# A change to a kernel

A Trainium2 kernel in Tile. Each change is traced through the code before it is run; then its result is given, and at the end why.

## The inputs

From the reference program:

~~~python
D_MODEL = 1024
BATCH = 1
SEQ = 256
DEPTH = 1
HEAD_DIM = 64
BRANCH_W = D_MODEL // 4
N_BRANCH = 4
N_HEADS = BRANCH_W // HEAD_DIM
SC_K = 3
SB_BLOCK = 128
SSM_GROUPS = 2
SSM_STATE = 64
SSM_CONV_K = 4
SSM_CHUNK = 256
SSM_CONV_DIM = BRANCH_W + 2 * SSM_GROUPS * SSM_STATE
MOBA_BLOCK = 256
MOBA_TOPK = 3
MOBA_QCHUNK = 128
SEQ_MULTIPLE = 256
FFN_HIDDEN = ((8 * D_MODEL + 3 * 256 - 1) // (3 * 256)) * 256
RMS_EPS = 1e-6
W_A_IN = 3 * BRANCH_W
W_B_IN = 3 * BRANCH_W
W_C_IN = BRANCH_W + SSM_CONV_DIM + N_HEADS
W_D_IN = 3 * BRANCH_W
W_G_IN = N_BRANCH * D_MODEL
IN_SPLITS = [W_A_IN, W_A_IN + W_B_IN, W_A_IN + W_B_IN + W_C_IN,
             W_A_IN + W_B_IN + W_C_IN + W_D_IN]
N_IN = W_A_IN + W_B_IN + W_C_IN + W_D_IN + W_G_IN
DEPTH_2 = 2
N_MIXERS = 2
RET_HEADS = 4
RET_QK_DIM = D_MODEL // RET_HEADS
RET_V_DIM = 2 * RET_QK_DIM
RET_QK_WIDTH = RET_HEADS * RET_QK_DIM
RET_V_WIDTH = RET_HEADS * RET_V_DIM
RET_IN_WIDTH = 2 * RET_QK_WIDTH + 2 * RET_V_WIDTH
def setup_inputs(seed=0):
    out = dict(first_inputs(seed))
    for name, value in second_inputs(seed + 1).items():
        if name != "x":
            out[name + "_2"] = value
    return out
def setup_inputs(seed=0):
    import zlib
    import numpy as np
    out = dict(_drawn_inputs(seed))
    spreads = {}
    factors = {}
    for name, (base, spread) in spreads.items():
        noise = np.random.default_rng([zlib.crc32(name.encode()), seed]).standard_normal(out[name].shape)
        drawn = base * np.exp(spread * noise) if base else spread * noise
        out[name] = __import__('jax').numpy.asarray(drawn.astype(out[name].dtype))
    for name, factor in factors.items():
        out[name] = (out[name] * factor).astype(out[name].dtype)
    return out
~~~

## The kernel

This version passes the check below. Parts that the changes do not touch are left out, as marked.

~~~python
from contextlib import ExitStack
import numpy as np
import concourse.bass as bass
import concourse.tile as tile
from concourse import mybir
from concourse._compat import with_exitstack
F32 = mybir.dt.float32
F32R = mybir.dt.float32r
I32 = mybir.dt.int32
AF = mybir.ActivationFunctionType
ALU = mybir.AluOpType
AX = mybir.AxisListType
P = 128
D = 1024
S = 256
KD = 8
FF = 2816
NFF = FF // P
E = 8
FE = 3584
NFE = FE // P
UN = 2048
UE = 42
EPS = 1e-6
NEG = -1.0e30
C_N1, C_N2, C_FG, C_MIX0, C_MIX1, C_FFN0, C_FFN1 = (8 * i for i in range(7))
C_SNG = 56
C_CA = 58
C_SCW = 64
C_SCB = 80
C_SD = 84
C_GN = 86
C_DTB = 102
C_ALOG = 106
C_RDL = 110
C_SMALL = 118
NCOL = 118 + 8 * 4 + 8 * 8
O_ID = 0
O_TLT = 128
O_IOTA = 256
O_BEF = 384
O_IO8 = 512
O_MD = 520
O_MS = 904
O_TLE = 1288
O_TGE = 1544
NCST = 1672
H_F2 = 2 * 134 + 1
@with_exitstack
def kernel_body(
    ctx: ExitStack,
    tc: tile.TileContext,
    xT_d: bass.AP,
    ws_d: bass.AP,
    cols_d: bass.AP,
    cst_d: bass.AP,
    rot_d: bass.AP,
    fnorm_d: bass.AP,
    out: bass.AP,
    stop: str = "",
    dbg: dict | None = None,
):
    nc = tc.nc
    NU = ws_d.shape[0]
    WB = 4
    HP = 300
    ZB = 1
    HU = UN // 2
    NRAW, R2N, R3N, R4N = 6, 4, 2, 1
    const = ctx.enter_context(tc.tile_pool(name="const", bufs=1))
    rawp = ctx.enter_context(tc.tile_pool(name="rawp", bufs=NRAW))
    wp = ctx.enter_context(tc.tile_pool(name="wp", bufs=WB))
    psp = ctx.enter_context(tc.tile_pool(name="psp", bufs=2, space=bass.MemoryType.PSUM))
    ctx.enter_context(tc.manual_schedule(engines={mybir.EngineType.PE, mybir.EngineType.SP}))
    def dump(name, ap):
        if dbg and name in dbg:
            nc.gpsimd.dma_start(dbg[name], ap.bitcast(F32) if ap.dtype != F32 else ap)
    raw = []
    wq = []
    nf = [0]
    def fetch(pool):
        if nf[0] < NU:
            t = pool.tile([P, UN], F32, tag="raw", name="raw")
            for h in range(2 if nf[0] == 0 else 1):
                n = HU if nf[0] == 0 else UN
                nc.sync.dma_start(t[:, h * n:(h + 1) * n], ws_d[nf[0]][:, h * n:(h + 1) * n])
                if nf[0] == 0 and h == 0:
                    for k in range(2, KD, 2):
                        nc.sync.dma_start(xT[:, k:k + 2], xT_d[:, k:k + 2])
            raw.append((t, pool))
            nf[0] += 1
    def more_room(name, n):
        pool = ctx.enter_context(tc.tile_pool(name=name, bufs=n))
        for _ in range(n):
            fetch(pool)
    half_ = [0, 0]
    def split(scales=None):
        if not raw or (half_[1] == H_F2 and scales is None):
            return
        half_[1] += 1
        r = raw[0][0][:, half_[0] * HU:(half_[0] + 1) * HU]
        wh = wp.tile([P, HU], F32R, tag="wh", name="wh")
        wl = wp.tile([P, HU], F32R, tag="wl", name="wl")
        if scales is None:
            nc.scalar.activation(out=wh, in_=r, func=AF.Copy)
            nc.vector.tensor_tensor(out=wl, in0=r, in1=wh.bitcast(F32), op=ALU.subtract)
        else:
            for t in range(2):
                o = slice(t * 512, t * 512 + 512)
                nc.scalar.activation(out=wh[:, o], in_=r[:, o], func=AF.Copy, scale=scales[:, t:t + 1])
                nc.vector.scalar_tensor_tensor(out=wl[:, o], in0=r[:, o], scalar=scales[:, t:t + 1],
                                               in1=wh[:, o].bitcast(F32), op0=ALU.mult, op1=ALU.subtract)
        wq.append((wh, wl))
        if half_[0]:
            fetch(raw.pop(0)[1])
        half_[0] ^= 1
    side = []
    def beside(gen, wait=1):
        side.append([wait, gen])
    def advance(item):
        try:
            item[0] = next(item[1]) or 1
        except StopIteration:
            side.remove(item)
    def finish_side():
        while side:
            for item in list(side):
                advance(item)
    def chain(*gens):
        for g in gens:
            yield from g()
    def half(ahead=True):
        for item in list(side):
            item[0] -= 1
            if item[0] <= 0:
                advance(item)
        if ahead:
            split()
        return wq.pop(0)
    def bank(tag="mm", shape=(P, 2, S)):
        return psp.tile(list(shape), F32, tag=tag, name=tag, bufs={"mm": 4, "sd": 2, "dn": 2}[tag])
    mm = nc.tensor.matmul
    def mm3T(ps, u, b, xh, xl, start, stop):
        wh, wl = u
        c = slice(b * P, (b + 1) * P)
        mm(ps, wh[:, c], xh, start=start, stop=False)
        mm(ps, wh[:, c], xl, start=False, stop=False)
        mm(ps, wl[:, c], xh, start=False, stop=stop)
    def unitT(xh, xl):
        ps = bank()
        for cb in range(2):
            u = half()
            for k in range(KD):
                mm3T(ps[:, cb], u, k, xh[:, k], xl[:, k], k == 0, k == KD - 1)
        return ps
    def unit_late(xh, xl, late=2):
        ps = [bank("mm", (P, S)) for _ in range(2)]
        us = []
        for cb in range(2):
            us.append(half())
            for k in range(KD - late):
                mm3T(ps[cb], us[cb], k, xh[:, k], xl[:, k], k == 0, False)
        for cb in range(2):
            for k in range(KD - late, KD):
                mm3T(ps[cb], us[cb], k, xh[:, k], xl[:, k], False, k == KD - 1)
        return ps
    def stripX(xh, xl, mid=None):
        pss = [bank("mm", (P, 512)) for _ in range(2)]
        for h in range(4):
            wh, wl = half()
            for t in range(2):
                ts_ = slice(t * P, (t + 1) * P)
                for kk in range(2):
                    k = 2 * h + kk
                    c = slice(kk * 512, (kk + 1) * 512)
                    mm(pss[t], xh[:, k, ts_], wh[:, c], start=k == 0, stop=False)
                    mm(pss[t], xl[:, k, ts_], wh[:, c], start=False, stop=False)
                    mm(pss[t], xh[:, k, ts_], wl[:, c], start=False, stop=k == KD - 1)
            if h == 1 and mid is not None:
                mid()
        return pss
    def bc2(ap):
        return ap.unsqueeze(1).to_broadcast([P, 2, S])
    xT = const.tile([P, KD, S], F32, name="xT")
    cols = const.tile([P, NCOL], F32, name="cols")
    cst = const.tile([P, O_MD], F32, name="cst")
    sm = ctx.enter_context(tc.tile_pool(name="sm", bufs=2))
    pd1 = ExitStack()
    D1 = pd1.enter_context(tc.tile_pool(name="D1", bufs=1))
    pa = ExitStack()
    A = pa.enter_context(tc.tile_pool(name="A", bufs=1))
    pm = ExitStack()
    M = pm.enter_context(tc.tile_pool(name="M", bufs=1))
    cstA = M.tile([P, NCST - O_MD], F32, name="cstA")
    nc.sync.dma_start(cols, cols_d)
    nc.sync.dma_start(xT[:, 0:2], xT_d[:, 0:2])
    for _ in range(2):
        fetch(rawp)
    nc.sync.dma_start(cst, cst_d[:, 0:O_MD])
    nc.sync.dma_start(cstA, cst_d[:, O_MD:NCST])
    for _ in range(NRAW - 2):
        fetch(rawp)
    ident = cst[:, O_ID:O_ID + P]
    tlt = cst[:, O_TLT:O_TLT + P]
    iota1 = cst[:, O_IOTA:O_IOTA + P]
    io8 = cst[:, O_IO8:O_IO8 + 8]
    before = cst[:, O_BEF:O_BEF + 2 * E * E].rearrange("p (a e f) -> p a e f", a=2, e=E)
    mdiag, mstrict, tle, tge = (cstA[:, o - O_MD:o - O_MD + n] for o, n in
                                ((O_MD, 384), (O_MS, 384), (O_TLE, 256), (O_TGE, P)))
    ones = const.tile([P, P], F32, name="ones")
    nc.vector.memset(ones, 1.0)
    def col(c, n=1):
        return cols[:, c:c + n]
    xh = const.tile([P, KD, S], F32R, name="xh")
    xl = const.tile([P, KD, S], F32R, name="xl")
    ss = const.tile([P, S], F32, name="ss")
    ss2 = D1.tile([P, S], F32, name="ss2")
    rrow2 = D1.tile([P, S], F32, name="rrow2")
    rcol = const.tile([P, 2], F32, name="rcol")
    rcol2 = const.tile([P, 2], F32, name="rcol2")
    gmix = const.tile([P, KD], F32, name="gmix")
    lg = const.tile([P, 8], F32, name="lg")
    def rsqrt(dst, var, n, scale):
        v, a = (sm.tile([P, n], F32, tag=f"rs{i}_{n}", name=f"rs{i}") for i in range(2))
        h = sm.tile([P, n], I32, tag=f"rsh_{n}", name="rsh")
        nc.vector.tensor_scalar(out=v, in0=var, scalar1=scale, scalar2=EPS, op0=ALU.mult, op1=ALU.add)
        nc.vector.tensor_scalar(out=h, in0=v.bitcast(I32), scalar1=1, scalar2=None, op0=ALU.logical_shift_right)
        y = sm.tile([P, n], F32, tag=f"rsy_{n}", name="rsy")
        nc.vector.tensor_scalar(out=y.bitcast(I32), in0=h, scalar1=-1.0, scalar2=float(0x5F3759DF), op0=ALU.mult, op1=ALU.add)
        for i in range(3):
            nc.vector.scalar_tensor_tensor(out=a, in0=y, scalar=-0.5, in1=y, op0=ALU.mult, op1=ALU.mult)
            nc.vector.tensor_tensor(out=a, in0=a, in1=v, op=ALU.mult)
            nc.vector.scalar_tensor_tensor(out=dst if i == 2 else y, in0=a, scalar=1.5, in1=y, op0=ALU.add, op1=ALU.mult)
    def log1p_exp(x, n):
        e, u, l, d, m = (sm.tile([P, n], F32, tag=f"sp{i}_{n}", name=f"sp{i}", bufs=1) for i in range(5))
# ... lines 236 to 238 left out
        nc.scalar.activation(out=l, in_=u, func=AF.Ln)
        nc.vector.tensor_scalar(out=d, in0=u, scalar1=-1.0, scalar2=None, op0=ALU.add)
        nc.vector.tensor_scalar(out=m, in0=d, scalar1=0.0, scalar2=None, op0=ALU.is_equal)
        nc.vector.tensor_tensor(out=d, in0=d, in1=m, op=ALU.add)
        nc.vector.reciprocal(out=d, in_=d)
        nc.vector.tensor_tensor(out=l, in0=l, in1=d, op=ALU.mult)
        nc.vector.tensor_tensor(out=l, in0=l, in1=m, op=ALU.add)
        nc.vector.tensor_tensor(out=l, in0=l, in1=e, op=ALU.mult)
        return l
    def colsum(ssum):
        ps = bank("sd", (P, 2, 2))
        for t in range(2):
            mm(ps[:, t], ssum[:, t * P:(t + 1) * P], ones[:, 0:2], start=True, stop=True)
        return ps[:, :, 0]
    def rms_col(dst, ssum):
        rsqrt(dst, colsum(ssum), 2, 1.0 / D)
    def to_row(srcs):
        ps = bank("sd", (P, len(srcs) * P))
        for i, c in enumerate(srcs):
            dg = sm.tile([P, P], F32, tag="dg", name="dg")
            nc.vector.tensor_scalar(out=dg, in0=ident, scalar1=c, scalar2=None, op0=ALU.mult)
            mm(ps[:, i * P:(i + 1) * P], ones, dg, start=True, stop=True)
        return ps
    def rms_row(dst, c):
        nc.vector.tensor_copy(out=dst, in_=to_row([c[:, 0:1], c[:, 1:2]]))
    def resplit(c, n, gcol, ssum=None, first=False):
        for j in range(c, c + n):
            g = gcol[:, j:j + 1]
            nc.scalar.activation(out=xh[:, j], in_=xT[:, j], func=AF.Copy, scale=g)
            nc.vector.scalar_tensor_tensor(out=xl[:, j], in0=xT[:, j], scalar=g, in1=xh[:, j].bitcast(F32),
                                           op0=ALU.mult, op1=ALU.subtract)
        if ssum is not None:
            sumsq(c, n, ssum, first)
    def sumsq(c, n, ssum, first, scale=None):
        for j in range(c, c + n):
            kw = {} if scale is None else {"scale": scale[:, j:j + 1]}
            if first and j == c:
                nc.scalar.activation(out=ssum, in_=xT[:, j], func=AF.Square, **kw)
            else:
                sq = sm.tile([P, S], F32, tag="sq", name="sq")
                nc.scalar.activation(out=sq, in_=xT[:, j], func=AF.Square, **kw)
                eng = nc.vector if j == KD - 1 else nc.gpsimd
                eng.tensor_tensor(out=ssum, in0=ssum, in1=sq, op=ALU.add)
    resplit(0, 2, col(C_N1, 8))
    split()
    for c in range(2, KD, 2):
        resplit(c, 2, col(C_N1, 8))
    for _ in range(WB - 2):
        split()
    sumsq(0, KD, ss, True)
    with pa:
        rrow = A.tile([P, S], F32, name="rrow")
        y4 = [(A.tile([P, 2, S], F32R, name=f"y{i}h"), A.tile([P, 2, S], F32R, name=f"y{i}l")) for i in range(4)]
        gate = A.tile([P, 4, 4, S], F32, name="gate")
        def evT(ps, name, out_ap=None):
            t = M.tile([P, 2, S], F32, name=name) if out_ap is None else out_ap
            nc.vector.tensor_tensor(out=t, in0=ps, in1=bc2(rrow), op=ALU.mult)
            return t
        def hilo(dst, j, src):
            h, l = dst
            nc.scalar.activation(out=h[:, j], in_=src, func=AF.Copy)
            nc.vector.tensor_tensor(out=l[:, j], in0=src, in1=h[:, j].bitcast(F32), op=ALU.subtract)
        xbc = M.tile([P, 2, 3 + S], F32, name="xbc")
        xc = M.tile([P, 4, S], F32, name="xc")
        cx = M.tile([P, 2, 2 + S], F32, name="cx")
        nc.gpsimd.memset(xbc[:, :, 0:3], 0.0)
        nc.gpsimd.memset(cx[:, :, 0:2], 0.0)
        wdt = M.tile([P, KD, 4], F32, name="wdt")
        nc.gpsimd.tensor_tensor(out=wdt, in0=col(C_SMALL, 32).rearrange("p (k c) -> p k c", c=4),
                                in1=col(C_N1, 8).unsqueeze(2).to_broadcast([P, KD, 4]), op=ALU.mult)
        tnegT = M.tile([P, 256], F32, name="tnegT")
        nc.gpsimd.tensor_scalar(out=tnegT, in0=tle, scalar1=-NEG, scalar2=NEG, op0=ALU.mult, op1=ALU.add)
        dtx = M.tile([P, 16], F32, name="dtx")
        scr = xT.rearrange("p a b -> p (a b)")
        T01 = ((0, slice(0, P)), (1, slice(P, 384)))
        def moba(j, qT, kT, vb):
# ... lines 315 to 320 left out
            p = M.tile([P, 2, 384], F32, tag="t3a", name="mb_p")
            mx = sm.tile([P, 2, 2], F32, tag="mb_m", name="mb_m")
            l = sm.tile([P, 2, 2], F32, tag="mb_l", name="mb_l")
# ... lines 324 to 341 left out
            pT = M.tile([P, 2, 384], F32, tag="t3b", name="mb_pT")
# ... lines 343 to 351 left out
        def av(j, w, vb, vo, dst):
            ps = bank("sd", (P, S))
            for e in range(2):
                o = slice(64 * e, 64 * e + 64)
                vc = slice(vo + j * P + 64 * e, vo + j * P + 64 * e + 64)
                mm(ps[o, 0:S], vb[:, 0, vc], w[:, e, 0:S], start=True, stop=False)
                mm(ps[o, P:S], vb[:, 1, vc], w[:, e, S:384], start=False, stop=True)
            hilo(dst, j, ps)
        def stick(j, qT, kT, vb):
            z = M.tile([P, 2, 384], F32, tag="t3a", name="sb_z")
            a = M.tile([P, 2, 384], F32, tag="t3b", name="sb_a")
# ... lines 363 to 384 left out
        def dt_proj():
            ps = bank("dn", (P, 2, 4))
            for t in range(2):
                for k in range(KD):
                    mm(ps[:, t], xT[:, k, t * P:(t + 1) * P], wdt[:, k], start=k == 0, stop=k == KD - 1)
            for t in range(2):
                nc.vector.scalar_tensor_tensor(out=dtx[:, 4 * t:4 * t + 4], in0=ps[:, t], scalar=rcol[:, t:t + 1],
                                               in1=col(C_DTB, 4), op0=ALU.mult, op1=ALU.add)
            nc.vector.tensor_copy(out=dtx[:, 8:16], in_=col(C_RDL, 8))
        def tap(dst, src, w):
            t = M.tile([P, S], F32, tag="tap", name="tap", bufs=2)
            nc.scalar.activation(out=t, in_=src, func=AF.Copy, scale=col(w))
            nc.gpsimd.tensor_tensor(out=dst, in0=dst, in1=t, op=ALU.add)
        def conv_s(b0):
            for b in (b0, b0 + 1):
                w = C_SCW + 4 * b
                nc.scalar.activation(out=xc[:, b], in_=xbc[:, b - b0, 3:3 + S], func=AF.Identity, scale=col(w + 3),
                                     bias=col(C_SCB + b))
                for i in range(3):
                    tap(xc[:, b], xbc[:, b - b0, i:i + S], w + i)
        def ssd(zT):
            lp = log1p_exp(dtx, 16)
            dt = M.tile([P, 2, 4], F32, name="dt")
            adt = M.tile([P, 2, 4], F32, name="adt")
            ea = sm.tile([P, 4], F32, tag="ea", name="ea", bufs=1)
# ... lines 410 to 416 left out
            adb = M.tile([P, 4, 2, P], F32, tag="s4", name="adb")
# ... lines 418 to 421 left out
            acs = M.tile([P, 2, 4], F32, name="acs")
# ... lines 423 to 470 left out
            s4 = M.tile([P, 4, S], F32, tag="s4", name="s4")
            yg, sq = s4[:, 0:2], s4[:, 2:4]
            for g in range(2):
                nc.vector.scalar_tensor_tensor(out=yg[:, g], in0=xc[:, g], scalar=col(C_SD + g), in1=ps[:, g],
                                               op0=ALU.mult, op1=ALU.add)
            nc.vector.tensor_tensor(out=yg, in0=yg, in1=zT, op=ALU.mult)
            nc.scalar.activation(out=sq, in_=yg, func=AF.Square)
            yield 2
            ps = bank("dn", (P, 4, 2))
            for g in range(2):
                for t in range(2):
                    mm(ps[:, 2 * g + t], sq[:, g, t * P:(t + 1) * P], ones[:, 0:2], start=True, stop=True)
            rg = sm.tile([P, 4], F32, tag="rg", name="rg", bufs=1)
            rsqrt(rg, ps[:, :, 0], 4, 1.0 / P)
# ... lines 485 to 491 left out
        def conva(bg):
            cv = M.tile([P, 2, S], F32, tag="xa", name="cv")
            for j in range(2):
                w = C_CA + 3 * j
                nc.gpsimd.tensor_scalar(out=cv[:, j], in0=cx[:, j, 2:2 + S], scalar1=col(w + 2), scalar2=None, op0=ALU.mult)
                for i in range(2):
                    tap(cv[:, j], cx[:, j, i:i + S], w + i)
            nc.gpsimd.tensor_tensor(out=cv, in0=cv, in1=bg, op=ALU.mult)
            for j in range(2):
                hilo(y4[0], j, cv[:, j])
# ... lines 502 to 507 left out
        vbd = M.tile([P, 2, 512], F32, name="vbd")
# ... lines 509 to 531 left out
        for i, n in enumerate(("ya", "yb", "yc", "yd")):
            dump(n, y4[i][0])
        pm.close()
        if stop == "A":
            return
        nc.sync.dma_start(xT, xT_d)
        B = pa.enter_context(tc.tile_pool(name="B", bufs=2))
        mh = B.tile([P, KD, S], F32R, name="mh", bufs=1)
        ml = B.tile([P, KD, S], F32R, name="ml", bufs=1)
        def branch(c, gt):
            u = half()
            tt = []
            for ip in range(2):
# ... lines 545 to 549 left out
                t = B.tile([P, 2, S], F32, tag=f"bt{ip}", name=f"bt{ip}")
                nc.vector.tensor_tensor(out=t, in0=ps, in1=gt[:, 2 * ip:2 * ip + 2], op=ALU.mult)
                tt.append(t)
            eng = nc.vector if c == KD - 1 else nc.gpsimd
            eng.tensor_tensor(out=tt[0], in0=tt[0], in1=tt[1], op=ALU.add)
            eng.tensor_tensor(out=tt[1][:, 0], in0=tt[0][:, 0], in1=tt[0][:, 1], op=ALU.add)
# ... lines 556 to 559 left out
        for c in range(4, KD, 2):
            gg = []
            for _ in range(2):
                g = B.tile([P, 4, S], F32, tag="gate2", name="gate2")
                for h in range(2):
                    ps = unitT(xh, xl)
                    nc.vector.tensor_tensor(out=g[:, 2 * h:2 * h + 2], in0=ps, in1=bc2(rrow), op=ALU.mult)
                    nc.scalar.activation(out=g[:, 2 * h:2 * h + 2], in_=g[:, 2 * h:2 * h + 2], func=AF.Sigmoid)
                gg.append(g)
            for i in range(2):
                branch(c + i, gg[i])
        for cc in range(4):
            c = 2 * cc
            if cc:
                pj = unitT(mh, ml)
                pj = [pj[:, 0], pj[:, 1]]
            else:
                pj = unit_late(mh, ml)
            for j in range(2):
                nc.vector.tensor_tensor(out=xT[:, c + j], in0=xT[:, c + j], in1=pj[j], op=ALU.add)
            resplit(c, 2, col(C_N2, 8), ss, c == 0)
        dump("x1", xT)
    if stop == "B":
        pd1.close()
        return
    def ffn(after):
        with ExitStack() as pf:
            H = pf.enter_context(tc.tile_pool(name="H", bufs=1))
            T = pf.enter_context(tc.tile_pool(name="T", bufs=2))
            rrow = H.tile([P, S], F32, name="rrow")
            hh = H.tile([P, NFF, S], F32R, name="hh")
            hl = H.tile([P, NFF, S], F32R, name="hl")
            def act(j, ps):
                t = T.tile([P, 2, S], F32, tag="t", name="t")
                nc.vector.tensor_tensor(out=t, in0=ps, in1=bc2(rrow), op=ALU.mult)
                s = T.tile([P, S], F32, tag="s", name="s")
                nc.scalar.activation(out=s, in_=t[:, 0], func=AF.Silu)
                eng = nc.vector if j == NFF - 1 else nc.gpsimd
                eng.tensor_tensor(out=s, in0=s, in1=t[:, 1], op=ALU.mult)
                nc.scalar.activation(out=hh[:, j], in_=s, func=AF.Copy)
                nc.vector.tensor_tensor(out=hl[:, j], in0=s, in1=hh[:, j].bitcast(F32), op=ALU.subtract)
            ps0 = unitT(xh, xl)
            rms_col(rcol, ss)
            ps1 = unitT(xh, xl)
            rms_row(rrow, rcol)
            act(0, ps0)
            act(1, ps1)
            for j in range(2, NFF):
                act(j, unitT(xh, xl))
            b = 0
            for c in range(KD):
                ps = bank("mm", (P, S))
                for j in range(NFF):
                    if b % 8 == 0:
                        u = half()
                    mm3T(ps, u, b % 8, hh[:, j], hl[:, j], j == 0, j == NFF - 1)
                    b += 1
                nc.vector.tensor_tensor(out=xT[:, c], in0=xT[:, c], in1=ps, op=ALU.add)
                after(c)
    nc.vector.tensor_tensor(out=gmix, in0=col(C_FG, 8), in1=col(C_MIX0, 8), op=ALU.mult)
    def after1(c):
        resplit(c, 1, gmix, ss, c == 0)
        sumsq(c, 1, ss2, c == 0, scale=col(C_FG, 8))
    ffn(after1)
    dump("x2", xT)
    if stop == "C":
        pd1.close()
        return
    with ExitStack() as pr:
        R = pr.enter_context(tc.tile_pool(name="R", bufs=1))
        R2 = pr.enter_context(tc.tile_pool(name="R2", bufs=2))
        rot = R.tile([P, 2, S], F32, name="rot")
        dtab = R2.tile([P, 2, 2, S], F32, tag="gs", name="dtab", bufs=1)
        nc.sync.dma_start(rot, rot_d[:, 0:2 * S].rearrange("p (a b) -> p a b", a=2))
        nc.sync.dma_start(dtab, rot_d[:, 2 * S:6 * S].rearrange("p (a b c) -> p a b c", a=2, b=2))
        yh = R.tile([P, 16, S], F32R, name="yh")
        yl = R.tile([P, 16, S], F32R, name="yl")
        dec = R.tile([P, 4, 2, S], F32, name="dec")
        sT = {}
        yn_t = {}
        def rowscale_cols():
            rms_col(rcol, ss)
            v = sm.tile([P, 2], F32, tag="rs_q2", name="rs_q2", bufs=1)
            nc.vector.tensor_tensor(out=v, in0=rcol, in1=rcol, op=ALU.mult)
            nc.vector.tensor_tensor(out=v, in0=v, in1=colsum(ss2), op=ALU.mult)
            rsqrt(rcol2, v, 2, 1.0 / D)
            nc.vector.tensor_tensor(out=rcol2, in0=rcol2, in1=rcol, op=ALU.mult)
        def rotate(ps, tag):
            a = R2.tile([P, 2, S], F32, tag="ra", name="ra", bufs=1)
            b = R2.tile([P, 2, S], F32, tag="rb", name="rb", bufs=1)
            o = R2.tile([P, 2, S], F32, tag=tag, name=tag)
            nc.vector.tensor_tensor(out=a, in0=ps, in1=bc2(rot[:, 0]), op=ALU.mult)
            nc.vector.tensor_tensor(out=b, in0=ps, in1=bc2(rot[:, 1]), op=ALU.mult)
            nc.gpsimd.tensor_tensor(out=o[:, 0], in0=a[:, 0], in1=b[:, 1], op=ALU.subtract)
            nc.gpsimd.tensor_tensor(out=o[:, 1], in0=b[:, 0], in1=a[:, 1], op=ALU.add)
            return o
        def scores(h, q, k):
            ps = bank("sd", (P, 2, S))
            for m in range(2):
                for x in range(2):
                    mm(ps[:, m], k[:, x, m * P:(m + 1) * P], q[:, x], start=x == 0, stop=x == 1)
            sT[h] = R2.tile([P, 2, S], F32, tag="sT", name="sT")
            nc.vector.scalar_tensor_tensor(out=sT[h].rearrange("p a b -> p (a b)"), in0=ps.rearrange("p a b -> p (a b)"),
                                           scalar=0.0625, in1=dec[:, h].rearrange("p a b -> p (a b)"),
                                           op0=ALU.mult, op1=ALU.mult)
            yield 1
        def ret_av(h, v):
            for t in range(2):
# ... lines 668 to 670 left out
                st = sm.tile([P, 6], F32, tag="bn", name="bn")
                mv = sm.tile([P, 2], F32, tag="mv", name="mv")
                r = sm.tile([P, 1], F32, tag="bnr", name="bnr")
# ... lines 674 to 676 left out
                yn = R2.tile([P, 512], F32, tag=f"yn{t}", name="yn")
# ... lines 678 to 694 left out
        def scores_av(h, q, k, v):
            yield from scores(h, q, k)
            yield from ret_av(h, v)
        def rows0():
            rms_row(rrow2, rcol2)
            nc.vector.tensor_tensor(out=rot, in0=rot, in1=bc2(rrow2), op=ALU.mult)
        for h in range(4):
            pq = unitT(xh, xl)
            if h == 0:
                rowscale_cols()
            else:
                q = rotate(pq, "q")
            pk = unitT(xh, xl)
            if h:
                k = rotate(pk, "k")
                beside(scores(h, q, k), 3)
            vps = stripX(xh, xl, mid=rows0 if h == 0 else None)
            if h == 0:
                q = rotate(pq, "q")
# ... lines 714 to 719 left out
            v = R2.tile([P, 2, 512], F32, tag="v", name="v", bufs=1)
            for t in range(2):
                nc.scalar.activation(out=v[:, t], in_=vps[t], func=AF.Copy, scale=rcol2[:, t:t + 1])
            if h:
                beside(ret_av(h, v), 2)
            else:
                beside(scores_av(h, q, k, v), 2)
            gps = stripX(xh, xl)
            gs = R2.tile([P, 2, 512], F32, tag="gs", name="gs", bufs=1)
            for t in range(2):
                nc.scalar.activation(out=gs[:, t], in_=gps[t], func=AF.Silu, scale=rcol2[:, t:t + 1])
                nc.vector.tensor_tensor(out=yn_t[h, t], in0=yn_t[h, t], in1=gs[:, t], op=ALU.mult)
            beside(ret_y(h), 2)
            if h == 1:
                rms_row(rrow2, rcol)
                for c in range(KD):
                    nc.vector.scalar_tensor_tensor(out=xT[:, c], in0=xT[:, c], scalar=col(C_FG + c), in1=rrow2,
                                                   op0=ALU.mult, op1=ALU.mult)
                dump("h0", xT)
        for c in range(KD):
            ps = bank("mm", (P, S))
            for j in range(16):
                if j % 8 == 0:
                    u = half()
                mm3T(ps, u, j % 8, yh[:, j], yl[:, j], j == 0, j == 15)
            nc.vector.tensor_tensor(out=xT[:, c], in0=xT[:, c], in1=ps, op=ALU.add)
            resplit(c, 1, col(C_FFN0, 8), ss, c == 0)
        dump("h1", xT)
    if stop == "D":
        pd1.close()
        return
    pd1.close()
    more_room("raw2p", R2N)
    ffn(lambda c: resplit(c, 1, col(C_MIX1, 8), ss, c == 0))
    dump("h2", xT)
    if stop == "E":
        return
    Q = ctx.enter_context(tc.tile_pool(name="Q", bufs=1))
    acc = Q.tile([P, 2, D], F32, name="acc")
    identr = Q.tile([P, P], F32R, name="identr")
    nc.gpsimd.tensor_copy(out=identr, in_=ident)
    wrg = Q.tile([P, KD, E], F32, name="wrg")
    nc.gpsimd.tensor_tensor(out=wrg, in0=col(C_SMALL + 32, 64).rearrange("p (k c) -> p k c", c=E),
                            in1=col(C_FFN1, 8).unsqueeze(2).to_broadcast([P, KD, E]), op=ALU.mult)
    th = xh.rearrange("p (t a) s -> p t (a s)", t=2)
    tl = xl.rearrange("p (t a) s -> p t (a s)", t=2)
    if R3N:
        more_room("raw3p", R3N)
    with ExitStack() as pn:
        N = pn.enter_context(tc.tile_pool(name="N", bufs=1))
        zh = N.tile([P, KD, S], F32R, name="zh")
        zl = N.tile([P, KD, S], F32R, name="zl")
        f1h, f1l = half()
        fg = {}
        FW = 258
        def along_d(g):
            f = fg[g] = [N.tile([P, 2, FW], F32R, tag=f"f{n}", name=f"f{n}", bufs=3) for n in "hl"]
# ... lines 777 to 787 left out
        def prod(dst, f, o, cs):
            for t in range(2):
                c = slice(t * 512 + cs * S, t * 512 + cs * S + S)
                mm(dst, f[0][:, t, o], f2h[:, c], start=t == 0, stop=False)
                mm(dst, f[1][:, t, o], f2h[:, c], start=False, stop=False)
                mm(dst, f[0][:, t, o], f2l[:, c], start=False, stop=t == 1)
        def along_s(g):
# ... lines 795 to 797 left out
            sn = N.tile([P, S], F32, tag="sn", name="sn", bufs=2)
            z = N.tile([P, 2, S], F32, tag="z", name="z", bufs=ZB)
# ... lines 800 to 820 left out
        for g in range(4):
            along_s(g)
        xg, xT_ = {}, [xT[:, j] for j in range(KD)]
        lps2 = [bank("sd", (P, E)) for _ in range(2)]
        def to_tok(src, c, tag):
            ps = bank(tag, (P, 2, S))
            for t in range(2):
                for b in range(2):
                    nc.tensor.transpose(ps[:, t, b * P:(b + 1) * P], src[c + b][:, t * P:(t + 1) * P], ident)
            return ps, slice(c * P, c * P + S)
        def logits(c):
            for t in range(2):
                for k in (c, c + 1):
                    mm(lps2[t], xT[:, k, t * P:(t + 1) * P], wrg[:, k], start=k == 0, stop=k == KD - 1)
        def tokens(c):
            ps, o = to_tok(xg, c, "dn")
            nc.scalar.activation(out=th[:, :, o], in_=ps, func=AF.Copy)
            nc.vector.tensor_tensor(out=tl[:, :, o], in0=ps, in1=th[:, :, o].bitcast(F32), op=ALU.subtract)
        def tok_gen(c):
            logits(c)
            tokens(c)
            yield 1
        for cc in range(4):
            ps = unit_late(zh, zl) if cc == 0 else unitT(zh, zl)
            c = 2 * cc
            for j in range(2):
                nc.vector.tensor_tensor(out=xT[:, c + j], in0=xT[:, c + j], in1=ps[:, j] if cc else ps[j], op=ALU.add)
            for j in (c, c + 1):
                xg[j] = N.tile([P, S], F32, tag="xg", name="xg", bufs=3)
                nc.scalar.activation(out=xg[j], in_=xT[:, j], func=AF.Copy, scale=col(C_FFN1 + j))
            sumsq(c, 2, ss, c == 0)
            if cc < 2:
                beside(tok_gen(c), 2)
        dump("h3", xT)
        if stop == "F":
            finish_side()
# ... lines 857 to 860 left out
        pos = Q.tile([P, 2, E], F32, name="pos")
        L = Q.tile([P, 2, E], F32, name="L")
        cnt = Q.tile([P, 2, E], F32, name="cnt")
        both = Q.tile([P, 2, E], F32, name="both")
        dif = N.tile([P, 2, E, E], F32, tag="sn", name="dif", bufs=2)
        cmpt = N.tile([P, 2, E, 2, E], F32, tag="z", name="cmpt", bufs=ZB)
# ... lines 867 to 891 left out
    gts = Q.tile([P, 2, E], F32, name="gts")
    ovi = Q.tile([P, 2], I32, name="ovi")
    def weights_of_tokens():
        sel = [Q.tile([P, 2, E], F32, name=f"sel{i}") for i in range(2)]
        w12 = [Q.tile([P, 2], F32, name=f"w{i}") for i in range(2)]
        tmp = Q.tile([P, 2, E], F32, name="tmp8")
        for i in range(2):
            nc.vector.tensor_scalar(out=sel[i], in0=cnt, scalar1=float(i), scalar2=None, op0=ALU.is_equal)
            nc.vector.tensor_tensor(out=tmp, in0=sel[i], in1=L, op=ALU.mult)
            nc.vector.tensor_reduce(out=w12[i], in_=tmp, axis=AX.X, op=ALU.add)
        nc.vector.tensor_tensor(out=w12[1], in0=w12[1], in1=w12[0], op=ALU.subtract)
        nc.vector.tensor_tensor(out=w12[1], in0=w12[1], in1=rcol, op=ALU.mult)
        nc.scalar.activation(out=w12[1], in_=w12[1], func=AF.Exp)
        nc.vector.tensor_scalar(out=w12[0], in0=w12[1], scalar1=1.0, scalar2=None, op0=ALU.add)
        nc.vector.reciprocal(out=w12[0], in_=w12[0])
        nc.vector.tensor_tensor(out=w12[1], in0=w12[1], in1=w12[0], op=ALU.mult)
        for i in range(2):
            nc.vector.tensor_tensor(out=sel[i], in0=sel[i], in1=w12[i].unsqueeze(2).to_broadcast([P, 2, E]), op=ALU.mult)
        nc.vector.tensor_tensor(out=gts, in0=sel[0], in1=sel[1], op=ALU.add)
        ovf = Q.tile([P, 2], F32, name="ovf")
        nc.vector.tensor_scalar(out=tmp, in0=pos, scalar1=float(P), scalar2=None, op0=ALU.is_gt)
        nc.vector.tensor_reduce(out=ovf, in_=tmp, axis=AX.X, op=ALU.add)
        ps = bank("sd", (P, 2))
        mm(ps, ones, ovf, start=True, stop=True)
        nc.vector.tensor_copy(out=ovi, in_=ps)
    if R4N:
        more_room("raw4p", R4N)
    with ExitStack() as pe:
        G = pe.enter_context(tc.tile_pool(name="G", bufs=1))
        G2 = pe.enter_context(tc.tile_pool(name="G2", bufs=2))
        def gather(posc):
            so = G2.tile([P, 2, P], F32R, tag="so", name="so")
            for t in range(2):
                nc.vector.tensor_scalar(out=so[:, t], in0=iota1, scalar1=posc(t), scalar2=None, op0=ALU.is_equal)
            ex = G.tile([P, 2, KD, P], F32R, tag="ex", name="ex")
            sot = G2.tile([P, 2, P], F32R, tag="sot", name="sot")
            rs = G2.tile([P, 1], F32, tag="rsl", name="rsl")
            def tokens_of(hf):
                ps = bank("sd", (P, 4, P))
                for b in range(4):
                    c = slice((4 * hf + b) * P, (4 * hf + b + 1) * P)
                    for i, (src, t) in enumerate(((th, 0), (th, 1), (tl, 0), (tl, 1))):
                        mm(ps[:, b], src[:, t, c], so[:, t], start=i == 0, stop=i == 3)
                ks = slice(4 * hf, 4 * hf + 4)
                nc.scalar.activation(out=ex[:, 0, ks], in_=ps, func=AF.Copy)
                nc.vector.tensor_tensor(out=ex[:, 1, ks], in0=ps, in1=ex[:, 0, ks].bitcast(F32), op=ALU.subtract)
            def rest():
                ps = bank("sd", (P, 2 * P + 2))
                for t in range(2):
                    mm(ps[:, t * P:(t + 1) * P], so[:, t], identr, start=True, stop=True)
                for t in range(2):
                    mm(ps[:, 2 * P:2 * P + 1], so[:, t].bitcast(F32), rcol[:, t:t + 1], start=t == 0, stop=t == 1)
                nc.vector.tensor_copy(out=rs, in_=ps[:, 2 * P:2 * P + 1])
                nc.vector.tensor_copy(out=sot.rearrange("p a b -> p (a b)"), in_=ps[:, 0:2 * P])
            return ex, sot, rs, [lambda: tokens_of(0), lambda: tokens_of(1), rest]
        def experts(ex, rs, half_fn, hooks=None):
            eh, el = ex[:, 0], ex[:, 1]
            pd = [bank("dn", (P, 512)) for _ in range(2)]
            n = [0]
            sg, hq, ht = {}, {}, {}
            def nexth():
                if hooks and n[0] in hooks:
                    hooks[n[0]]()
                n[0] += 1
                return half_fn()
            def strip(mid=None):
                ps = bank("mm", (P, 512))
                for h in range(4):
                    if h == 2 and mid is not None:
                        mid()
                    wh, wl = nexth()
                    for kk in range(2):
                        k = 2 * h + kk
                        c = slice(kk * 512, (kk + 1) * 512)
                        mm(ps, eh[:, k], wh[:, c], start=k == 0, stop=False)
                        mm(ps, el[:, k], wh[:, c], start=False, stop=False)
                        mm(ps, eh[:, k], wl[:, c], start=False, stop=k == KD - 1)
                return ps
            def gate_strip(s, mid=None):
                ps = strip(mid)
                sg[s] = G2.tile([P, 512], F32, tag="sg", name="sg")
                nc.scalar.activation(out=sg[s], in_=ps, func=AF.Silu, scale=rs)
            def up_strip(s):
                ps = strip()
                hq[s] = G2.tile([P, 512], F32, tag="h", name="h")
                nc.vector.scalar_tensor_tensor(out=hq[s], in0=ps, scalar=rs, in1=sg[s], op0=ALU.mult, op1=ALU.mult)
            def turn(s):
                ps = bank("sd", (P, 4, P))
                for b in range(4):
                    nc.tensor.transpose(ps[:, b], hq[s][:, b * P:(b + 1) * P], ident)
                hh = G2.tile([P, 4, P], F32R, tag="hth", name="hth")
                hl = G2.tile([P, 4, P], F32R, tag="htl", name="htl")
                nc.scalar.activation(out=hh, in_=ps, func=AF.Copy)
                nc.vector.tensor_tensor(out=hl, in0=ps, in1=hh.bitcast(F32), op=ALU.subtract)
                ht[s] = (hh, hl)
            def down(s, mid=None):
                hh, hl = ht[s]
                for b in range(4):
                    if b == 2 and mid is not None:
                        mid()
                    wh, wl = nexth()
                    first, last_ = s == 0 and b == 0, s == 6 and b == 3
                    for hf in range(2):
                        c = slice(hf * 512, hf * 512 + 512)
                        mm(pd[hf], hh[:, b], wh[:, c], start=first, stop=False)
                        mm(pd[hf], hl[:, b], wh[:, c], start=False, stop=False)
                        mm(pd[hf], hh[:, b], wl[:, c], start=False, stop=last_)
            gate_strip(0)
            up_strip(0)
            for s in range(1, 7):
                gate_strip(s, lambda: turn(s - 1))
                up_strip(s)
                down(s - 1, (lambda: turn(6)) if s == 6 else None)
            down(6)
            return pd
        def result(pd):
            r = []
            for hf in range(2):
                yh = G2.tile([P, 512], F32R, tag="hth", name="yh")
                yl = G2.tile([P, 512], F32R, tag="htl", name="yl")
                nc.scalar.activation(out=yh, in_=pd[hf], func=AF.Copy)
                nc.vector.tensor_tensor(out=yl, in0=pd[hf], in1=yh.bitcast(F32), op=ALU.subtract)
                r.append((yh, yl))
            return r
        def combine(res, sot, gcol, hfs=range(2)):
            for hf in hfs:
                yh, yl = res[hf]
                for t in range(2):
                    ps = bank("sd", (P, 512))
                    mm(ps, sot[:, t], yh, start=True, stop=False)
                    mm(ps, sot[:, t], yl, start=False, stop=True)
                    o = slice(hf * 512, hf * 512 + 512)
                    nc.vector.scalar_tensor_tensor(out=acc[:, t, o], in0=ps, scalar=gcol(t), in1=acc[:, t, o],
                                                   op0=ALU.mult, op1=ALU.add)
        def gath(e):
            return gather(lambda t: pos[:, t, e:e + 1])
        fn = xT.rearrange("p a b -> p (a b)")[:, 0:D]
        nxt = gath(0)
        nxt[3][0]()
        nxt[3][1]()
        finish_rms()
        last = None
        for e in range(E):
            ex, sot, rs, _ = nxt
            if last:
                hooks = {4: lambda a=last: combine(*a, (0,)), 8: lambda a=last: combine(*a, (1,))}
            else:
                hooks = {1: nxt[3][2], 4: weights_of_tokens}
            if e + 1 < E:
                nxt = gath(e + 1)
                hooks.update(zip((77, 79, 81), nxt[3]))
            pd = experts(ex, rs, half, hooks)
            last = (result(pd), sot, lambda t, e=e: gts[:, t, e:e + 1])
            if e == 0:
                nc.sync.dma_start(fn, fnorm_d)
                n_over = [nc.values_load(ovi[0:1, t:t + 1], min_val=0, max_val=2 * S) for t in range(2)]
                dump("gts", gts)
                dump("pos", pos)
        combine(*last)
        with tc.tile_pool(name="O", bufs=1) as O:
            ecur = O.tile([P, E], F32, name="ecur")
            emask = O.tile([P, E], F32, name="emask")
            epos = O.tile([P, 2], F32, name="epos")
            egts = O.tile([P, 2], F32, name="egts")
            etmp = O.tile([P, 2, E], F32, name="etmp")
            with tc.If(n_over[0] + n_over[1] > 0):
                nc.vector.tensor_copy(out=ecur, in_=io8)
                with tc.For_i(0, E, 1) as ev:
                    nc.vector.tensor_scalar(out=emask, in0=ecur, scalar1=-8.0, scalar2=None, op0=ALU.is_equal)
                    for src, dst in ((pos, epos), (gts, egts)):
                        nc.vector.tensor_tensor(out=etmp, in0=src, in1=emask.unsqueeze(1).to_broadcast([P, 2, E]), op=ALU.mult)
                        nc.vector.tensor_reduce(out=dst, in_=etmp, axis=AX.X, op=ALU.add)
                    nc.vector.tensor_scalar(out=epos, in0=epos, scalar1=float(-P), scalar2=None, op0=ALU.add)
                    cnt_ = [0]
                    cur_ = []
                    def ohalf():
                        i, h = divmod(cnt_[0], 2)
                        if h == 0:
                            t = rawp.tile([P, UN], F32, tag="raw", name="oraw")
                            nc.sync.dma_start(t, ws_d[bass.ds(ev * UE + (NU - E * UE + i), 1)].rearrange("a p n -> p (a n)"))
                            cur_[:] = [t]
                        r = cur_[0][:, h * HU:(h + 1) * HU]
                        wh = wp.tile([P, HU], F32R, tag="wh", name="owh")
                        wl = wp.tile([P, HU], F32R, tag="wl", name="owl")
                        nc.scalar.activation(out=wh, in_=r, func=AF.Copy)
                        nc.vector.tensor_tensor(out=wl, in0=r, in1=wh.bitcast(F32), op=ALU.subtract)
                        cnt_[0] += 1
                        return wh, wl
                    oex, osot, ors, steps = gather(lambda t: epos[:, t:t + 1])
                    for f in steps:
                        f()
                    combine(result(experts(oex, ors, ohalf)), osot, lambda t: egts[:, t:t + 1])
                    nc.vector.tensor_scalar(out=ecur, in0=ecur, scalar1=-1.0, scalar2=None, op0=ALU.add)
        v4 = Q.tile([P, 2, 2], F32, name="v4")
        v = Q.tile([P, 2], F32, name="fv")
        r = Q.tile([P, 2], F32, name="fr")
        for hf in range(2):
            o = slice(hf * 512, hf * 512 + 512)
            for t in range(2):
                sq = G2.tile([P, 512], F32, tag="h", name="sqf")
                nc.vector.scalar_tensor_tensor(out=sq, in0=acc[:, t, o], scalar=1.0, in1=acc[:, t, o], op0=ALU.mult,
                                               op1=ALU.mult, accum_out=v4[:, t, hf:hf + 1])
                nc.gpsimd.tensor_tensor(out=acc[:, t, o], in0=acc[:, t, o], in1=fn[:, o], op=ALU.mult)
        nc.vector.tensor_tensor(out=v, in0=v4[:, :, 0], in1=v4[:, :, 1], op=ALU.add)
        rsqrt(r, v, 2, 1.0 / D)
        for hf in range(2):
            o = slice(hf * 512, hf * 512 + 512)
            for t in range(2):
                if t:
                    nc.scalar.activation(out=acc[:, t, o], in_=acc[:, t, o], func=AF.Copy, scale=r[:, t:t + 1])
                else:
                    nc.vector.tensor_scalar(out=acc[:, t, o], in0=acc[:, t, o], scalar1=r[:, t:t + 1], scalar2=None, op0=ALU.mult)
                nc.sync.dma_start(out[t * P:(t + 1) * P, o], acc[:, t, o])
def _T2(blocks):
    a = np.stack(blocks)
    n = a.shape[0] // 16
    return np.ascontiguousarray(a.reshape(n, 16, P, P).transpose(0, 2, 1, 3)).reshape(n, P, UN)
def _wT(W, cbs):
    return _T2([W[k * P:(k + 1) * P, c:c + P] for c in cbs for k in range(W.shape[0] // P)])
def _wX(W, c0s):
    o = []
    for c in c0s:
        a = W[:, c:c + 512].reshape(-1, 4, P, 512)
        o.append(np.ascontiguousarray(a.transpose(0, 2, 1, 3)).reshape(-1, P, UN))
    return np.concatenate(o)
def _fourier():
    i = np.arange(256)
    ang = 2.0 * np.pi * ((i[:, None] * i[None, :]) % 256) / 256.0
    c, s = np.cos(ang), np.sin(ang)
    u = np.zeros((P, UN), np.float64)
    for k in range(2):
        r = slice(k * P, (k + 1) * P)
# ... lines 1124 to 1129 left out
def pack(inputs):
# ... lines 1131 to 1141 left out
    def gates(cs):
        parts.append(_wT(w, [og + i * D + c * P for c in cs for i in range(4)]))
    def branches(cs):
        parts.append(_T2([wb[i, k * P:(k + 1) * P, c * P:(c + 1) * P] for c in cs for i in range(4) for k in range(2)]))
# ... lines 1146 to 1158 left out
    parts.append(_wT(f["ret_w_out_2"][0], range(0, D, P)))
    dg, du = f["dense_w_gate_2"][0], f["dense_w_up_2"][0]
    parts.append(_T2([m[k * P:(k + 1) * P, j * P:(j + 1) * P] for j in range(NFF) for m in (dg, du) for k in range(KD)]))
    parts.append(_wT(f["dense_w_down_2"][0], range(0, D, P)))
    parts.append(_fourier())
# ... lines 1164 to 1166 left out
    for e in range(E):
        g, u = f["moe_w_gate_2"][0, e], f["moe_w_up_2"][0, e]
        dn = np.ascontiguousarray(f["moe_w_down_2"][0, e].reshape(14, 2, P, D).transpose(0, 2, 1, 3)).reshape(14, P, UN)
        for s in range(7):
            parts.append(_wX(g, [512 * s]))
# ... lines 1172 to 1177 left out
    def put(c, v):
        a = np.asarray(v).reshape(-1, P).T
        cols[:, c:c + a.shape[1]] = a
# ... lines 1181 to 1222 left out
    for m in range(2):
        d = n[None, :] - (m * P + i)[:, None]
        rot[:, (2 + m) * S:(3 + m) * S] = np.maximum(d, 0)
        rot[:, (4 + m) * S:(5 + m) * S] = np.maximum(-d, 0)
    xT = np.ascontiguousarray(f["x"][0].T.reshape(KD, P, S).transpose(1, 0, 2))
    fnorm = np.ascontiguousarray(np.broadcast_to(f["final_norm_2"], (P, D)))
    return {"xT": xT, "ws": ws, "cols": cols, "cst": cst, "rot": rot, "fnorm": fnorm}
def kernel(**inputs):
    import concourse.bacc as _bacc
# ... lines 1232 to 1235 left out
    for name, a in pack(inputs).items():
        arrays[f"in_{name}_dram"] = a
        args.append(nc.dram_tensor(f"in_{name}_dram", a.shape, mybir.dt.from_np(a.dtype), kind="ExternalInput").ap())
    args.append(nc.dram_tensor("out_0_dram", (S, D), F32, kind="ExternalOutput").ap())
# ... lines 1240 to 1244 left out
~~~

## The check

Each version is built for the chip and then run in the instruction-level simulator with its race detector on. The run must end, and the outputs must be finite and agree with the reference within bounds. A version can fail by a data race, a semaphore race, a deadlock, NaN or inf, wrong values, a read of memory that it has not written, or a refusal by the build. The simulator fills memory that was never written with NaN and refuses most reads of bytes that still belong to an earlier tile. Tile gives a tile its slot at its first write; tiles of one tag take their slots in the order in which the code first writes them, while other ready work may be reordered; a deadlock over slots is found when the kernel is built.

## Change 1, to the kernel above

~~~diff
--- before.py
+++ after.py
@@ -80,9 +80,10 @@
     nf = [0]
     def fetch(pool):
         if nf[0] < NU:
-            t = pool.tile([P, UN], F32, tag="raw", name="raw")
-            for h in range(2 if nf[0] == 0 else 1):
-                n = HU if nf[0] == 0 else UN
+            t = pool if isinstance(pool, bass.AP) else pool.tile([P, UN], F32, tag="raw", name="raw")
+            ends = nf[0] in (0, NU - 1)
+            for h in range(2 if ends else 1):
+                n = HU if ends else UN
                 nc.sync.dma_start(t[:, h * n:(h + 1) * n], ws_d[nf[0]][:, h * n:(h + 1) * n])
                 if nf[0] == 0 and h == 0:
                     for k in range(2, KD, 2):
@@ -185,6 +186,8 @@
     cols = const.tile([P, NCOL], F32, name="cols")
     cst = const.tile([P, O_MD], F32, name="cst")
     sm = ctx.enter_context(tc.tile_pool(name="sm", bufs=2))
+    pt = ExitStack()
+    TMP = pt.enter_context(tc.tile_pool(name="TMP", bufs=2, side="right"))
     pd1 = ExitStack()
     D1 = pd1.enter_context(tc.tile_pool(name="D1", bufs=1))
     pa = ExitStack()
@@ -255,7 +258,7 @@
     def to_row(srcs):
         ps = bank("sd", (P, len(srcs) * P))
         for i, c in enumerate(srcs):
-            dg = sm.tile([P, P], F32, tag="dg", name="dg")
+            dg = TMP.tile([P, P], F32, tag="dg", name="dg")
             nc.vector.tensor_scalar(out=dg, in0=ident, scalar1=c, scalar2=None, op0=ALU.mult)
             mm(ps[:, i * P:(i + 1) * P], ones, dg, start=True, stop=True)
         return ps
@@ -275,7 +278,7 @@
             if first and j == c:
                 nc.scalar.activation(out=ssum, in_=xT[:, j], func=AF.Square, **kw)
             else:
-                sq = sm.tile([P, S], F32, tag="sq", name="sq")
+                sq = TMP.tile([P, S], F32, tag="sq", name="sq")
                 nc.scalar.activation(out=sq, in_=xT[:, j], func=AF.Square, **kw)
                 eng = nc.vector if j == KD - 1 else nc.gpsimd
                 eng.tensor_tensor(out=ssum, in0=ssum, in1=sq, op=ALU.add)
@@ -581,6 +584,7 @@
         dump("x1", xT)
     if stop == "B":
         pd1.close()
+        pt.close()
         return
     def ffn(after):
         with ExitStack() as pf:
@@ -624,6 +628,7 @@
     dump("x2", xT)
     if stop == "C":
         pd1.close()
+        pt.close()
         return
     with ExitStack() as pr:
         R = pr.enter_context(tc.tile_pool(name="R", bufs=1))
@@ -747,6 +752,7 @@
         dump("h1", xT)
     if stop == "D":
         pd1.close()
+        pt.close()
         return
     pd1.close()
     more_room("raw2p", R2N)
@@ -914,8 +920,10 @@
         ps = bank("sd", (P, 2))
         mm(ps, ones, ovf, start=True, stop=True)
         nc.vector.tensor_copy(out=ovi, in_=ps)
+    pt.close()
     if R4N:
         more_room("raw4p", R4N)
+    fetch(xT.rearrange("p a b -> p (a b)"))
     with ExitStack() as pe:
         G = pe.enter_context(tc.tile_pool(name="G", bufs=1))
         G2 = pe.enter_context(tc.tile_pool(name="G2", bufs=2))
@@ -1025,7 +1033,6 @@
                                                    op0=ALU.mult, op1=ALU.add)
         def gath(e):
             return gather(lambda t: pos[:, t, e:e + 1])
-        fn = xT.rearrange("p a b -> p (a b)")[:, 0:D]
         nxt = gath(0)
         nxt[3][0]()
         nxt[3][1]()
@@ -1043,10 +1050,11 @@
             pd = experts(ex, rs, half, hooks)
             last = (result(pd), sot, lambda t, e=e: gts[:, t, e:e + 1])
             if e == 0:
-                nc.sync.dma_start(fn, fnorm_d)
                 n_over = [nc.values_load(ovi[0:1, t:t + 1], min_val=0, max_val=2 * S) for t in range(2)]
                 dump("gts", gts)
                 dump("pos", pos)
+        fn = rawp.tile([P, UN], F32, tag="raw", name="fn")[:, 0:D]
+        nc.sync.dma_start(fn, fnorm_d)
         combine(*last)
         with tc.tile_pool(name="O", bufs=1) as O:
             ecur = O.tile([P, E], F32, name="ecur")
~~~

### Trace

1. Hunks in diff order.
 - `fetch`: the destination is `pool` itself when it is a `bass.AP`. Unit `NU - 1` is now loaded as two halves.
 - New right-side pool `TMP`, bufs=2, held in `pt`.
 - `to_row`: tag `dg` moves from `sm` to `TMP`.
 - `sumsq`: tag `sq` moves from `sm` to `TMP`.
 - Stops B, C and D: `pt.close()` is added.
 - Before `raw4p`: `pt.close()`. After it: `fetch(xT.rearrange(...))`, so xT becomes one more weight slot.
 - The alias `fn = xT...[:, 0:D]` is removed.
 - The `fn` DMA leaves `e == 0`. `fn` is now a `rawp` tile, tag `raw`, first written after the expert loop.

2. Halved last unit. `ends = nf[0] in (0, NU - 1)` gives n = 1024, and h = 0, 1 cover 0:1024 and 1024:2048 of both sides. The nested xT load still asks for `nf[0] == 0 and h == 0`, so it runs only once. `nf[0] += 1` comes after the loop, so both halves use the same index. `split` reads `r = raw[0][0][:, half_[0] * HU:(half_[0] + 1) * HU]`, which is one half each time, and every byte it reads has its own DMA. Closed.

3. Shape and kind of the new destination. xT is `[P, KD, S]` = [128, 8, 256] F32, so the flattened view is [128, 2048], equal to `UN`. Both operands of the DMA are F32, so nothing is cast, and SP may issue it as a plain copy. The readers are a ScalarE Copy and a VectorE subtract with F32 SBUF inputs, the same kinds as for a pool tile. Is the view a `bass.AP`? The code passes such views to engines and applies `.rearrange` and slicing to them, as it did in the former `fn`. The printed lines do not show the class. If the test were false, `pool.tile` would be called on a view, and the build would stop there. Nothing printed points to that.

4. Queue order with the extra slot. At the new line, `raw` holds the rotation of rawp (6), raw2p (4), raw3p (2) and raw4p (1), and the xT entry goes to the end. Units are fetched in rising `nf[0]` and appended in the same order, and `raw.pop(0)` takes the oldest, so unit order is kept. First trip of the xT entry: half 0 is split, then half 1, then `fetch(raw.pop(0)[1])` calls `fetch` with the same view, and the next unit is loaded over it. Middle trips repeat this every 14 units. Last trip: `nf[0] < NU` is false, so nothing is appended. `split` returns when `raw` is empty, and `wq` still holds the remaining converted halves. Number and order of halves are unchanged.

5. Does a reload of xT overtake its readers? The write in `fetch` follows, in code order, the `nc.scalar.activation` and `nc.vector.tensor_tensor` that read the view. Tile records accesses to the tile and puts the write after the reads. The reads of the new data likewise wait for the DMA. The full count of a DMA's semaphore is what marks landed data, as the Trainium skill's DMA page, "DMA: Bandwidth & Descriptors", states; with generated waits no partial count is used here. No unordered pair appears.

6. Is the old xT dead at the new line? The side generators are checked by hand. `tok_gen(0)` is queued after cc = 0 with wait 2, so it runs at the second half of cc = 1 and finishes at the first half of cc = 2. `tok_gen(2)` runs at the second half of cc = 2 and finishes at the first half of cc = 3. Both are gone before routing. The logits and tokens of cc = 2, 3 must precede `pos`, which `gath(0)` reads.

7. One reader remains: `acc` must receive the transposed residual, and its writer is in the left-out lines. The former code overwrote xT only after expert 0, so death by that time is known, while death at the new point is not proved by it. `finish_rms()` is called after the new fetch, and its body is also left out. Its visible purpose is `rcol`, which `rest` and `weights_of_tokens` read, and `rms_col(rcol, ss)` needs `ss`, not xT. `weights_of_tokens`, `gather` and `experts` read th, tl, pos, L, cnt and rcol, never xT. No printed line reads old xT after the fetch.

8. Could the xT DMA block SP for ever? SP is manually ordered, so it waits for old readers before later fetches go out. Those readers are earlier in code, and the weights of stage F were fetched before them. They need nothing behind the new DMA. No cycle.

9. Lifetime of `TMP`. `sq` users are `sumsq` calls up to h3, and `dg` users are `to_row` calls in the two ffns, the mixer and retention. All of these precede `pt.close()`. Later printed code uses `sm` through `rsqrt`, and the final square uses G2 tag `h`. `weights_of_tokens` is only defined before the close, and its body allocates from Q and PSUM. `finish_rms` would fail only if it used `to_row` or `sumsq`; its printed consumers want columns, so nothing visible needs a row.

10. Pool nesting and space. `TMP` sits on the right, so its close need not follow pd1 in the left stack. Its size is 2 × 512 + 2 × 1024 = 3072 bytes, exactly what `sm` gives up, so the total does not grow while it is open and falls by 3072 after the close. Bytes reused by raw4p, G or G2 come after a tracked release. The new `fn` adds no slot. Stop F leaves `pt` open, but the kernel is checked with `stop = ""`.

11. `fn` in `rawp`. All weights are consumed by the end of the loop over e, so a slot becomes free once the last `split` readers finish. The DMA writes [128, 1024], columns 0:1024, and the only reads are `fn[:, o]` with o in 0:512 and 512:1024. All bytes read are written.

12. Does holding `fn` starve the overflow loop? `ohalf` takes `rawp.tile(... tag="raw")` 42 times per trip, while `fn` lives until the final gpsimd multiply after the loop. A strict rotation of six would reach `fn`'s slot at the sixth `oraw` and stop. Tile instead allocates from a pool of free slots, so `fn` keeps one and five circulate. Each `oraw` is read by its two splits and released before long; one suffices for progress. `fn` is written before the If, so its content does not depend on the branch taken. The suspicion closes on free-pool allocation.

13. Removal of the old DMA. It wrote xT at the end of e = 0, and if kept it would have destroyed weights. It is gone, and no `fn` read precedes the new one. `values_load` stays after e = 0, with `ovi` written by hook 4. `combine(*last)` touches sot, gts, acc and hth/htl, none of them `fn`.

14. Weighing. The riskiest new access is the weight DMA over xT before expert 0. It closes on the reader list of step 6 and on tracked tile dependences, with the unseen `acc` fill as the residue. Second is the long-lived `fn` slot, closed by free-slot allocation. No certain fault was met, so the forecast is that this version passes.

Verdict before the run: it passes the check (chance of passing: 77 in 100).

### Result

The version deadlocked.

~~~text
DeadlockException: Deadlock detected!
Tile oraw_18881 (needed by I-18797, BassTileConditionalBlock from kernel.py::1065) is waiting for a slot of tag 'raw' of pool 'rawp' (bufs=6); only 1 of that tag's slots is held (by fn_18771), but this control-flow block can't start until as many are free as its body uses.
If the tiles on a line above must be live at the same time, raise bufs= for their tag or give some of them another tag.
  line 1248, in kernel: with _tile.TileContext(nc) as tc:
~~~

## Trying a fix

The message says that the conditional block needs tile `oraw_18881` of tag `raw`, pool `rawp` (bufs=6), and that `fn_18771` holds one slot. The block cannot start until as many slots are free as its body uses. `ohalf` writes a new `oraw` for every two of an expert's 84 halves, 42 tiles, so the body takes all six slots. The change's line `fn = rawp.tile(...)` is written before `tc.If`, and `fn[:, o]` is read only after the block, so just five can be free at its start. Step 12 judged progress inside the loop, where one slot would do, and missed this entry condition. One repair is to give `fn` 1024 columns outside that tag, live across the block. xT has them: its weights are consumed after the loop over `e`.

~~~diff
--- before.py
+++ after.py
@@ -1054,5 +1054,5 @@
                 dump("gts", gts)
                 dump("pos", pos)
-        fn = rawp.tile([P, UN], F32, tag="raw", name="fn")[:, 0:D]
+        fn = xT.rearrange("p a b -> p (a b)")[:, 0:D]
         nc.sync.dma_start(fn, fnorm_d)
         combine(*last)
~~~

With `fn` a view of xT, no `raw` tile is live at the block, so its six slots can be free. The `fnorm_d` load stays after the expert loop, behind the splits that read the last weights in xT, and Tile tracks that order. No space is added, and the block never touches xT. The remaining risk is a fault hidden by the build stop: the first weight load over xT rests on left-out readers that fill `acc`. Chance of passing: 90 in 100.

The patched version passed the check.

The run confirms that with `fn` in xT no `raw` tile is held across the block and the build finishes; the patched version was not run on a chip. The patch cures the fault. It keeps xT as a weight slot, the late `fnorm_d` load, the halved last unit and `TMP`. The load of `fn` now waits for the last weights in xT. No other printed place holds a `raw` tile across the block.

## Why change 1 failed

Tile schedules everything inside an `If` as one unit, and by the message such a block starts only when its body's slots are free. The slot of `fn` is freed by the final multiply, which needs `acc`, and the block's `combine` also updates `acc`. This closes the cycle. Before the change `fn` lay in xT, so it took no slot from the block.

On a chip. The build stops while the instructions are being ordered, so no program exists and nothing reaches a chip.

The trace in hindsight. Step 12 went wrong. It found the right place, "Does holding `fn` starve the overflow loop?", and closed it with "`fn` keeps one and five circulate" and "one suffices for progress". That assumed slots inside a `tc.If` are granted one tile at a time, as in straight-line code. Whether the block must have its slots before it starts was never asked.

The printed code gave reason to ask: the tile is first written before `with tc.If(n_over[0] + n_over[1] > 0):` and last read after it, and the body asks for the same pool and tag far more often than `NRAW`.

Step 14 repeated the closure with "closed by free-slot allocation". The counts of 14 slots, 42 tiles and 3072 bytes are right.

To carry over. When a change puts a tile that is written before a Tile `If` block, not used in its body, and read after it into a pool and tag that the body uses, subtract its slot first and compare the rest with the number of that tag's slots the whole body uses. Tiles of one tag share its slots, so that number is at most `bufs`: here 42 tiles use six slots, and five were left. The block is admitted as one unit, so progress tile by tile inside it does not count.
